# A change to a kernel

A Trainium2 kernel in Tile for eight cores. Each change is traced through the code before it is run; then its result is given, and at the end why.

## The inputs

From the reference program:

~~~python
D_MODEL = 1024
BATCH = 1
SEQ = 256
DEPTH = 1
GRID_W = 64
CTX_LEN = 256
EPS = 1e-6
RET_HEADS = 4
RET_QK_DIM = 256
RET_V_DIM = 512
RET_CHUNK = 128
ATTN_HEADS = 8
ATTN_KV_HEADS = 2
ATTN_HEAD_DIM = 128
Q_BLOCK = 128
ROPE_THETA = 10000.0
N_EXPERTS = 32
TOP_K = 4
EXPERT_FF = 1024
SWIGLU_LIMIT = 7.0
SWIGLU_ALPHA = 1.702
RET_QK_W = RET_HEADS * RET_QK_DIM
RET_V_W = RET_HEADS * RET_V_DIM
ATTN_Q_W = ATTN_HEADS * ATTN_HEAD_DIM
ATTN_KV_W = ATTN_KV_HEADS * ATTN_HEAD_DIM
IN_SIZES = (RET_QK_W, RET_QK_W, RET_V_W, RET_V_W, ATTN_Q_W, ATTN_KV_W, ATTN_KV_W, D_MODEL, D_MODEL)
IN_WIDTH = sum(IN_SIZES)
kernel_name = 'hybrid_retention_gqa_moe_diffusion_block'
_drawn_inputs = setup_float32
def setup_float32(seed: int = 0) -> dict:
    key = jax.random.key(0)
    ks = jax.random.split(key, 24)
    f32 = jnp.float32
    def nrm(k, shape, scale):
        return jax.random.normal(k, shape, f32) * scale
    base = -np.log1p(-2.0 ** (-5.0 - np.arange(RET_HEADS)))
    raw = jnp.asarray(np.log(np.expm1(base)).astype(np.float32))
    return {
        'x': nrm(ks[0], (BATCH, SEQ, D_MODEL), 1.0),
        'c': nrm(ks[1], (BATCH, D_MODEL), 1.0),
        'ctx': nrm(ks[2], (BATCH, CTX_LEN, D_MODEL), 1.0),
        'c_ctx': nrm(ks[3], (D_MODEL,), 1.0),
        'norm1': 1.0 + nrm(ks[4], (DEPTH, D_MODEL), 0.01),
        'norm2': 1.0 + nrm(ks[5], (DEPTH, D_MODEL), 0.01),
        'w_ada': nrm(ks[6], (DEPTH, D_MODEL, 6 * D_MODEL), 0.5 * D_MODEL ** -0.5),
        'b_ada': nrm(ks[7], (DEPTH, 6 * D_MODEL), 0.01),
        'w_in': nrm(ks[8], (DEPTH, D_MODEL, IN_WIDTH), D_MODEL ** -0.5),
        'ret_decay_f': raw + nrm(ks[9], (DEPTH, RET_HEADS), 0.05),
        'ret_decay_b': raw + nrm(ks[10], (DEPTH, RET_HEADS), 0.05),
        'attn_q_norm': 1.0 + nrm(ks[11], (DEPTH, ATTN_HEAD_DIM), 0.01),
        'attn_k_norm': 1.0 + nrm(ks[12], (DEPTH, ATTN_HEAD_DIM), 0.01),
        'w_ret_o': nrm(ks[13], (DEPTH, RET_V_W, D_MODEL), RET_V_W ** -0.5),
        'w_attn_o': nrm(ks[14], (DEPTH, ATTN_Q_W, D_MODEL), ATTN_Q_W ** -0.5),
        'w_out': nrm(ks[15], (DEPTH, D_MODEL, D_MODEL), D_MODEL ** -0.5),
        'w_router': nrm(ks[16], (DEPTH, D_MODEL, N_EXPERTS), D_MODEL ** -0.5),
        'b_router': nrm(ks[17], (DEPTH, N_EXPERTS), 0.01),
        'w_exp_in': nrm(ks[18], (DEPTH, N_EXPERTS, D_MODEL, 2 * EXPERT_FF), D_MODEL ** -0.5),
        'b_exp_in': nrm(ks[19], (DEPTH, N_EXPERTS, 2 * EXPERT_FF), 0.01),
        'w_exp_out': nrm(ks[20], (DEPTH, N_EXPERTS, EXPERT_FF, D_MODEL), EXPERT_FF ** -0.5),
        'b_exp_out': nrm(ks[21], (DEPTH, N_EXPERTS, D_MODEL), 0.01),
    }
def setup_float32(seed=0):
    import zlib
    import numpy as np
    out = dict(_drawn_inputs(seed))
    spreads = {}
    factors = {'norm1': 7.471,
     'norm2': 3.955,
     'b_ada': 3.001,
     'attn_q_norm': 8.0,
     'attn_k_norm': 8.0,
     'b_router': 21.897,
     'b_exp_in': 21.419,
     'b_exp_out': 64.0}
    for name, (base, spread) in spreads.items():
        noise = np.random.default_rng([zlib.crc32(name.encode()), seed]).standard_normal(out[name].shape)
        drawn = base * np.exp(spread * noise) if base else spread * noise
        out[name] = __import__('jax').numpy.asarray(drawn.astype(out[name].dtype))
    for name, factor in factors.items():
        out[name] = (out[name] * factor).astype(out[name].dtype)
    return out
def setup_inputs():
    return {k: jnp.asarray(v).astype(jnp.bfloat16) for k, v in setup_float32(0).items()}
~~~

## The kernel

This version passes the check below. Parts that the changes do not touch are left out, as marked.

~~~python
import math
import numpy as np
import ml_dtypes
import concourse.bass as bass
from concourse import mybir
BF = mybir.dt.bfloat16
F32 = mybir.dt.float32
AF = mybir.ActivationFunctionType
OP = mybir.AluOpType
AX = mybir.AxisListType
ET = mybir.EngineType
G8 = [list(range(8))]
EIGHT = ("core_a", "core_b", "hbm")
EPS = 1e-6
CAP = 64
def input_shard_spec():
    return {
# ... lines 18 to 20 left out
        "b_exp_out": (None, None, EIGHT),
        "w_ret_o": (None, None, EIGHT),
        "w_attn_o": (None, None, EIGHT),
        "w_out": (None, None, EIGHT),
        "ret_decay_f": (None, ("core_a", "core_b")),
        "ret_decay_b": (None, ("core_a", "core_b")),
    }
def _consts():
# ... lines 29 to 37 left out
    rows = np.arange(4); cols = np.arange(64)
    cR = np.cos(fr[:, None] * rows); sR = sg[:, None] * np.sin(fr[:, None] * rows)
    cC = np.cos(fr[:, None] * cols); sC = sg[:, None] * np.sin(fr[:, None] * cols)
    fa = f32[k % 32]
    sga = np.where((k % 64) < 32, -1.0, 1.0)
    iota = np.broadcast_to(np.arange(64)[None, :], (128, 64))
    b = np.concatenate([ident, p64, p32, upper, iota, cR, sR, cC, sC], axis=1)
# ... lines 45 to 56 left out
C_CR, C_SR, C_CC, C_SC, C_END = 576, 580, 584, 648, 712
def kernel(tc, ins, outs):
    nc = tc.nc
    pe, act, dve, pool, sp = nc.tensor, nc.scalar, nc.vector, nc.gpsimd, nc.sync
    pid = nc.sync.partition_id()
    pidv = nc.vector.partition_id()
    consts = nc.inline_tensor(_consts(), name="kconst")
    rconst = nc.inline_tensor(_rope_attn(), name="rconst")
    x_d, ctx_d = ins["x"][0], ins["ctx"][0]
    wada, wi = ins["w_ada"][0], ins["w_in"][0]
    def evac_eng(i):
        return dve if i % 2 == 0 else act
    def copy(i, out, in_):
        if i % 2 == 0:
            dve.tensor_copy(out=out, in_=in_)
        else:
            act.copy(out=out, in_=in_)
    def affine(i, out, in_, scale, bias):
        if i % 2 == 0:
            dve.tensor_scalar(out=out, in0=in_, scalar1=scale, scalar2=bias, op0=OP.mult, op1=OP.add)
        else:
            act.activation(out=out, in_=in_, func=AF.Identity, scale=scale, bias=bias)
    def allgather(o, i, pat, stream):
        with tc.collective(replica_groups=G8, shared_outs=[o], sems=1, stream=stream) as cc:
            inc = cc.remote_dma_broadcast_einops(o, i, remote_sem=cc.sems[0], repeat=pat)
# ... lines 82 to 88 stand in the diff
    def small(shape, name, dt=F32):
        return ap_.tile(shape, dt, name=name)
    def T(shape, name, tag, dt=F32, bufs=1):
        return ap_.tile(shape, dt, name=name, tag=tag, bufs=bufs)
    EU = [(e, u) for e in range(4) for u in range(3)]
    wt = {}
    def load_unit(e, u, pl, tag):
        t = pl.tile([128, 8192], BF, name=f"w_{e}_{u}", tag=tag)
        wt[e, u] = t
        for k in range(8):
            if u < 2:
                src = ins["w_exp_in"][0, e, k * 128:(k + 1) * 128, :].rearrange("p (g h f) -> p g h f", g=2, h=2)[:, :, u, :]
                sp.dma_start(out=t[:, k * 1024:(k + 1) * 1024].rearrange("p (g f) -> p g f", g=2), in_=src)
            else:
                sp.dma_start(out=t[:, k * 1024:(k + 1) * 1024], in_=ins["w_exp_out"][0, e, k * 128:(k + 1) * 128, :])
    def rsqrt(out, in_, scale):
        act.activation(out=out, in_=in_, func=AF.Ln, scale=scale, bias=epst[:])
        act.activation(out=out, in_=out, func=AF.Exp, scale=-0.5)
    def sigmoid(out, in_):
        act.activation(out=out, in_=in_, func=AF.Exp, scale=-1.0)
        act.activation(out=out, in_=out, func=AF.Ln, bias=1.0)
        act.activation(out=out, in_=out, func=AF.Exp, scale=-1.0)
    ms = tc.manual_schedule(engines={ET.PE, ET.Activation, ET.DVE, ET.SP})
    ms.__enter__()
    act.add_instruction(mybir.InstLoadActFuncSet(name=nc.get_next_instruction_name(), act_func_set_id=6, engine=ET.Activation, ins=[], outs=[]))
# ... lines 114 to 137 stand in the diff
    dve.memset(ones_b[:], 1.0)
    dve.memset(onesf2[:], 1.0)
    th = small([128, 8, 2], "th")
    sigmoid(th[:], cs[:])
    scb = small([128, 8, 2, 2], "scb", BF)
    dve.tensor_tensor(out=th[:], in0=th[:], in1=cs[:], op=OP.mult)
    dve.tensor_copy(out=scb[:, :, 0, :], in_=th[:])
    dve.tensor_tensor(out=scb[:, :, 1, :], in0=th[:], in1=scb[:, :, 0, :], op=OP.subtract)
    pm = ps([128, 2, 2, 2])
    for m in range(2):
        for k in range(8):
            pe.matmul(pm[:, m], lhsT=wa1[:, k, m * 128:(m + 1) * 128], rhs=scb[:, k], start=k == 0, stop=k == 7)
    m1 = small([128, 2, 2], "m1")
    m1h = small([128, 2, 2], "m1h")
    dve.tensor_tensor(out=m1h[:], in0=pm[:, :, 0, :], in1=ba1[:].unsqueeze(2).broadcast_to([128, 2, 2]), op=OP.add)
    dve.tensor_tensor(out=m1[:], in0=pm[:, :, 1, :], in1=m1h[:], op=OP.add)
    m1a = small([128, 8, 4], "m1a")
    allgather(m1a[:], m1[:].rearrange("p a b -> p (a b)"), "R p f -> S p R f", "mod1")
    wv = ap_.tile([128, 8, 384], BF, name="wv", tag="wv")
    dve.memset(wv[:, 0, 0:1], 0.0)
    def wload(name, off, w, tile_=None, c0=0):
        t = tile_ if tile_ is not None else ap_.tile([128, 8, w], BF, name=name, tag=name)
        sp.dma_start(out=t[:, :, c0:c0 + w], in_=wi[:, bass.ds(off, w)].rearrange("(k p) f -> p k f", p=128))
        return t
# ... lines 162 to 172 stand in the diff
    sp.dma_start(out=rca[:], in_=rconst[:, :])
    wqa = wload("wqa", 6144 + pid * 128, 128)
    wk = wload("wk", 1024 + head * 256, 256)
    wq = wload("wq", head * 256, 256)
# ... lines 177 to 190 stand in the diff
        pool.tensor_tensor(out=dst[:].rearrange("p (r c) -> p r c", r=4),
                           in0=rca[:, c0:c0 + 4].unsqueeze(2).broadcast_to([128, 4, 64]),
                           in1=rca[:, c0 + 4:c0 + 68].unsqueeze(1).broadcast_to([128, 4, 64]), op=OP.mult)
    ss = small([128, 4], "ss")
    rs = small([128, 4], "rs")
    hT = ap_.tile([128, 8, 512], BF, name="hT", tag="hT")
    hL = ap_.tile([128, 8, 512], BF, name="hL", tag="hL")
    dg = T([128, 4, 2, 128], "dg", "sT", BF)
    for v in range(2):
        sq = T([128, 1024], "sq", "rn", BF, 2)
        act.activation(out=sq[:], in_=xs[:, 2 * v, :], func=AF.Square, accum_out=ss[:, 2 * v:2 * v + 1])
        sq = T([128, 1024], "sq", "rn", BF, 2)
        dve.scalar_tensor_tensor(out=sq[:], in0=xs[:, 2 * v + 1, :], scalar=1.0, in1=xs[:, 2 * v + 1, :], op0=OP.mult,
                                 op1=OP.mult, accum_out=ss[:, 2 * v + 1:2 * v + 2])
        rsqrt(rs[:, 2 * v:2 * v + 2], ss[:, 2 * v:2 * v + 2], 1.0 / 1024)
        for u in (2 * v, 2 * v + 1):
            dve.tensor_scalar(out=dg[:, u, 0, :], in0=ident, scalar1=rs[:, u:u + 1], scalar2=None, op0=OP.mult)
            dve.scalar_tensor_tensor(out=dg[:, u, 1, :], in0=ident, scalar=rs[:, u:u + 1], in1=dg[:, u, 0, :],
                                     op0=OP.mult, op1=OP.subtract)
    pts = {}
    for v in range(2):
        for k2 in range(4):
            pt = pts[v, k2] = ps([128, 2, 256])
            for k in range(2):
                for t in range(2):
                    for l in range(2):
# ... lines 217 to 224 stand in the diff
                             in1=n1[:].unsqueeze(2).broadcast_to([128, 8, 2]), op0=OP.add, op1=OP.mult)
    for v in range(2):
        b = 1 - v
# ... lines 228 to 242 stand in the diff
        o = ps([128, cols.stop - cols.start])
        for k in range(8):
            pe.matmul(o[:], lhsT=w[:, k, m0:m0 + 128], rhs=hT[:, k, cols], start=k == 0, stop=k == 7)
        return o
    def proj2(w, cols):
        o = ps([128, cols.stop - cols.start])
        for i, h in enumerate((hT, hL)):
            for k in range(8):
                pe.matmul(o[:], lhsT=w[:, k, :], rhs=h[:, k, cols], start=i + k == 0, stop=i + k == 8)
        return o
    v = ap_.tile([128, 4, 384], BF, name="v")
    def vproj(t):
        o = ps([128, 384])
        for k in range(8):
            pe.matmul(o[:], lhsT=hT[:, k, t * 128:(t + 1) * 128], rhs=wv[:, k, :], start=k == 0, stop=k == 7)
        dve.tensor_copy(out=v[:, t, :], in_=o[:])
    kaT = small([128, 512], "kaT")
    qaT = small([128, 256], "qaT")
# ... lines 261 to 267 stand in the diff
        pn = ps([128, n])
        pe.matmul(pn[:], lhsT=onesf2[:], rhs=s2[:], start=True, stop=True)
        r = T([128, n], "rn", "rn", F32, 2)
        rsqrt(r[:], pn[:], 1.0 / 128)
        dve.scalar_tensor_tensor(out=outt, in0=o[:], scalar=qkn[:, col:col + 1], in1=r[:], op0=OP.mult, op1=OP.mult)
    def rope_attn(src, dst):
        pr = ps([128, 256])
        pe.matmul(pr[:], lhsT=p32f[:], rhs=src, start=True, stop=True)
        t1 = T([128, 256], "rp1", "rp1", F32, 2)
        t2 = T([128, 256], "rp2", "rp2", F32, 2)
        pool.tensor_tensor(out=t1[:], in0=src, in1=cA[:], op=OP.mult)
        dve.tensor_tensor(out=t2[:], in0=pr[:], in1=sA[:], op=OP.mult)
        dve.tensor_tensor(out=dst, in0=t1[:], in1=t2[:], op=OP.add)
    kT = T([128, 2, 512], "kT", "kT", BF)
    qT = T([128, 2, 256], "qT", "qT", BF)
    def kproj(a):
        o = proj(wk, a * 128, ALL)
        kr = T([128, 256], "kr", "kr", BF, 4)
        act.copy(out=kr[:], in_=o[:, 256:512])
        act.copy(out=kT[:, a, 0:256], in_=o[:, 0:256])
        return kr
    def qproj(a):
        o = proj(wq, a * 128, X)
        qr = T([128, 256], "qr", "kr", BF, 4)
        act.copy(out=qr[:], in_=o[:])
        return qr
    def rope_ret(src, dst, a):
        pr = ps([128, 256])
        pe.matmul(pr[:], lhsT=cst[:, C_P64:C_P64 + 128], rhs=src[:], start=True, stop=True)
        t1 = T([128, 256], "rp1", "rp1", F32, 2)
        t2 = T([128, 256], "rp2", "rp2", F32, 2)
        if a == 0:
            c = cst[:, C_CR:C_CR + 4].unsqueeze(2).broadcast_to([128, 4, 64])
            s = cst[:, C_SR:C_SR + 4].unsqueeze(2).broadcast_to([128, 4, 64])
        else:
            c = cst[:, C_CC:C_CC + 64].unsqueeze(1).broadcast_to([128, 4, 64])
            s = cst[:, C_SC:C_SC + 64].unsqueeze(1).broadcast_to([128, 4, 64])
        v4 = lambda z: z.rearrange("p (r c) -> p r c", r=4)
        pool.tensor_tensor(out=v4(t1[:]), in0=v4(src[:]), in1=c, op=OP.mult)
        dve.tensor_tensor(out=v4(t2[:]), in0=v4(pr[:]), in1=s, op=OP.mult)
# ... lines 308 to 317 stand in the diff
    s2q = square(oq, 256)
    qknorm(s2k, ok, 512, 1, kan[:])
    k0 = kproj(0)
    qknorm(s2q, oq, 256, 0, qan[:])
    k1 = kproj(1)
    pool.tensor_copy(out=kaT[:, 0:256], in_=kan[:, 0:256])
    rope_attn(kan[:, 256:512], kaT[:, 256:512])
    q0 = qproj(0)
    rope_attn(qan[:], qaT[:])
# ... lines 327 to 355 stand in the diff
        o = ps([128, 256])
        for a in range(2):
            pe.matmul(o[:], lhsT=kT[:, a, kt * 128:(kt + 1) * 128], rhs=qT[:, a, :], start=a == 0, stop=a == 1)
        dve.tensor_tensor(out=sT[:, kt, :], in0=o[:], in1=D[:, kt, :], op=OP.mult)
    def scores(qt):
        o = ps([128, 512])
        pe.matmul(o[:], lhsT=qaT[:, qt * 128:(qt + 1) * 128], rhs=kaT[:], start=True, stop=True)
        mx = small([128, 1], f"mx{qt}")
        dve.reduce_max(out=mx[:], in_=o[:], axis=AX.X)
        dve.tensor_scalar(out=mx[:], in0=mx[:], scalar1=-sc, scalar2=None, op0=OP.mult)
        P = T([128, 512], "P", "rn", F32, 2)
# ... lines 367 to 373 stand in the diff
        pt = ps([128, 4, 128], BF)
        for kt in range(4):
            pe.transpose(pt[:, kt, :], Pb[:, kt * 128:(kt + 1) * 128], ident)
        act.copy(out=PT[:, :, qt * 128:(qt + 1) * 128], in_=pt[:])
    PT = T([128, 4, 256], "PT", "wqa", BF)
    pay = T([128, 3, 256], "pay", "wka", BF)
    for kt in range(4):
        ret_scores(kt)
    Pb0 = scores(0)
    oT = ps([128, 2, 256])
    for a in range(2):
        for kt in range(4):
            pe.matmul(oT[:, a, :], lhsT=v[:, kt, a * 128:(a + 1) * 128], rhs=sT[:, kt, :], start=kt == 0, stop=kt == 3)
    osq = ap_.tile([128, 2, 256], BF, name="osq")
    act.activation(out=osq[:], in_=oT[:], func=AF.Square)
    Pb1 = scores(1)
    pq = ps([128, 256])
    for a in range(2):
        pe.matmul(pq[:], lhsT=ones_b[:], rhs=osq[:, a, :], start=a == 0, stop=a == 1)
    sq1 = T([1, 256], "sq1", "qan")
    dve.tensor_copy(out=sq1[:], in_=pq[0:1, :])
# ... lines 395 to 401 stand in the diff
        sigmoid(tg[:], o[:])
        dve.tensor_tensor(out=sg[:, a, :], in0=tg[:], in1=o[:], op=OP.mult)
        dve.tensor_tensor(out=og[:, a, :], in0=oT[:, a, :], in1=sg[:, a, :], op=OP.mult)
    gproj(0)
    ptrans(0, Pb0)
    gproj(1)
    ptrans(1, Pb1)
    oa = ps([128, 256])
# ... lines 410 to 415 stand in the diff
    dve.reduce_sum(out=sqs[:], in_=own.rearrange("p r f -> p f r"), axis=AX.X)
    pb = ps([128, 256])
    pe.matmul(pb[:], lhsT=ones_f, rhs=sqs[:], start=True, stop=True)
# ... lines 419 to 487 stand in the diff
        pe.matmul(pR[:], lhsT=wro[:, i, :], rhs=RA[i % 2][:, i // 2, :], start=i == 0, stop=i == 15)
# ... lines 489 to 527 stand in the diff
        inc += cc.remote_dma_broadcast_einops(lpA[:], lp[:].rearrange("p t f -> p (t f)"), remote_sem=cc.sems[0],
# ... lines 529 to 570 stand in the diff
            dve.tensor_scalar(out=S[:, t, e, :], in0=io64, scalar1=posn[:, t, e:e + 1], scalar2=mof[:, t, e:e + 1],
# ... lines 572 to 595 stand in the diff
        pe.transpose(o[:, t * 128:(t + 1) * 128], cb[:, t, :], ident)
    dve.tensor_copy(out=combT[:], in_=o[:])
# ... lines 598 to 615 stand in the diff
    dve.memset(one64[:], 1.0)
    for e in range(4):
        if e == 1:
            load_unit(3, 2, wp, "u0")
        hs = slice(e * CAP, (e + 1) * CAP)
        gl = mp.tile([128, 8, CAP], BF, name="gl", tag="gl", bufs=2)
        for u in range(2):
            w1 = wt[e, u][:].rearrange("p (k g f) -> p k g f", k=8, g=2)
            pa = pm_.tile([128, 2, 4, CAP], F32, name="pa", tag="pa", bufs=2)
            for g in range(2):
                for f in range(4):
                    f0 = g * 1024 + (u * 4 + f) * 128
                    pe.matmul(pa[:, g, f, :], lhsT=b1[32 * e:32 * e + 1, f0:f0 + 128], rhs=one64[32 * e:32 * e + 1, :],
                              start=True, stop=False)
                    for k in range(8):
                        pe.matmul(pa[:, g, f, :], lhsT=w1[:, k, g, f * 128:(f + 1) * 128], rhs=hG[:, k, hs],
                                  start=False, stop=k == 7)
            gt = mp.tile([128, 4, CAP], F32, name="gt", tag="gt", bufs=2)
            sgm = mp.tile([128, 4, CAP], F32, name="sgm", tag="sgm", bufs=2)
            ut = mp.tile([128, 4, CAP], F32, name="ut", tag="ut", bufs=2)
            dve.tensor_scalar(out=gt[:], in0=pa[:, 0], scalar1=7.0, scalar2=None, op0=OP.min)
            act.activation(out=sgm[:], in_=gt[:], func=AF.Tanh, scale=1.702 / 2)
            dve.tensor_scalar(out=ut[:], in0=pa[:, 1], scalar1=7.0, scalar2=-7.0, op0=OP.min, op1=OP.max)
            dve.scalar_tensor_tensor(out=ut[:], in0=ut[:], scalar=1.0, in1=gt[:], op0=OP.add, op1=OP.mult)
            dve.scalar_tensor_tensor(out=gl[:, u * 4:(u + 1) * 4, :], in0=sgm[:], scalar=1.0, in1=ut[:], op0=OP.add,
                                     op1=OP.mult)
        w2 = wt[e, 2][:].rearrange("p (k f) -> p k f", k=8)
        po = pm_.tile([CAP, 2, 512], F32, name="po", tag="po")
# ... lines 644 to 646 left out
        oe = mp.tile([CAP, 2, 512], BF, name="oe", tag="oe", bufs=2)
        for n in range(2):
            copy(n, oe[:, n, :], po[:, n, :])
            for t in range(2):
                pe.matmul(pY[:, t, n * 512:(n + 1) * 512], lhsT=SWT[:, e, t * 128:(t + 1) * 128], rhs=oe[:, n, :],
                          start=e == 0, stop=e == 3)
    ys = wp2.tile([128, 8, 2, 128], BF, name="ys", tag="u6")
# ... lines 654 to 656 left out
    yr = wp2.tile([128, 8, 256], BF, name="yr", tag="u7")
    with tc.collective(replica_groups=G8, shared_outs=[yr[:]], sems=1, stream="fin") as cc:
        inc = cc.remote_dma_broadcast_einops(yr[:], ys[:].rearrange("p s t f -> p s (t f)"), remote_sem=cc.sems[0],
                                             rearrange="R p S f -> S p R f")
        cc.wait_inc(cc.sems[0], inc, acquire=[yr[:]])
    pf = pm_.tile([128, 2, 128], F32, name="pf", tag="pa", bufs=2)
    for r in range(8):
        pe.matmul(pf[:], lhsT=idk[:], rhs=yr[:, r, :], start=r == 0, stop=r == 7)
    fo = mp.tile([128, 2, 128], F32, name="fo")
    fb = mp.tile([128, 2, 128], BF, name="fb")
    dve.tensor_tensor(out=fo[:], in0=pf[:], in1=g2b, op=OP.mult)
    dve.tensor_tensor(out=fb[:], in0=fo[:], in1=xb[:], op=OP.add)
    fA = wp2.tile([128, 2, 8, 128], BF, name="fA", tag="u8")
    with tc.collective(replica_groups=G8, shared_outs=[fA[:]], sems=1, stream="out") as cc:
        inc = cc.remote_dma_broadcast_einops(fA[:], fb[:], remote_sem=cc.sems[0], repeat="R p t f -> S p t R f")
        cc.wait_inc(cc.sems[0], inc, acquire=[fA[:]])
# ... lines 673 to 679 stand in the diff
~~~

## The check

Each version is built for the chip and then run in the instruction-level simulator with its race detector on. The run must end, and the outputs must be finite and agree with the reference within bounds. A version can fail by a data race, a semaphore race, a deadlock, NaN or inf, wrong values, a read of memory that it has not written, or a refusal by the build. The simulator fills memory that was never written with NaN and refuses most reads of bytes that still belong to an earlier tile. Tile gives a tile its slot at its first write; tiles of one tag take their slots in the order in which the code first writes them, while other ready work may be reordered; a deadlock over slots is found when the kernel is built.

## Change 1, to the kernel above

~~~diff
--- before.py
+++ after.py
@@ -82,7 +82,8 @@
             cc.wait_inc(cc.sems[0], inc, acquire=[o])
     kp = tc.alloc_tile_pool(name="keep", bufs=1)
     wp = tc.alloc_tile_pool(name="wexp", bufs=1)
-    ap_ = tc.alloc_tile_pool(name="attn", bufs=1)
+    lt = tc.alloc_tile_pool(name="late", bufs=1)
+    ap_ = tc.alloc_tile_pool(name="attn", bufs=1, side="right")
     pp = tc.alloc_tile_pool(name="ps1", bufs=8, space=bass.MemoryType.PSUM)
     def ps(shape, dt=F32):
         return pp.tile(shape, dt, tag="p", name="p")
@@ -114,24 +115,27 @@
     cs = ap_.tile([128, 8, 2], BF, name="cs")
     wa1 = ap_.tile([128, 8, 256], BF, name="wa1", tag="wa1")
     ba1 = ap_.tile([128, 2], BF, name="ba1")
-    cst = ap_.tile([128, C_END], BF, name="cst")
+    cst = lt.tile([128, C_END], BF, name="cst")
     xs = ap_.tile([128, 4, 1024], BF, name="xs", tag="xs")
     n1 = ap_.tile([128, 8], BF, name="n1")
+    dec = ap_.tile([128, 2], BF, name="dec")
     sp.dma_start(out=cs[:, :, 0], in_=ins["c"][0, :].rearrange("(p k) -> p k", p=128))
     act.dma_start(out=cs[:, :, 1], in_=ins["c_ctx"][:].rearrange("(p k) -> p k", p=128))
     sp.dma_start(out=wa1[:], in_=wada[:, bass.ds(pid * 256, 256)].rearrange("(p k) f -> p k f", p=128))
     sp.dma_start(out=ba1[:], in_=ins["b_ada"][0, bass.ds(pid * 256, 256)].rearrange("(m p) -> p m", p=128))
+    sp.dma_start(out=dec[:, 0:1], in_=ins["ret_decay_f"][0, :].partition_broadcast(128))
+    sp.dma_start(out=dec[:, 1:2], in_=ins["ret_decay_b"][0, :].partition_broadcast(128))
     act.dma_start(out=cst[:], in_=consts[:, :])
     sp.dma_start(out=xs[:, 0:2, :], in_=ctx_d[:, :].rearrange("(t p) f -> p t f", p=128))
-    act.dma_start(out=n1[:], in_=ins["norm1"][0, :].rearrange("(k p) -> p k", p=128))
     sp.dma_start(out=xs[:, 2:4, :], in_=x_d[:, :].rearrange("(t p) f -> p t f", p=128))
+    sp.dma_start(out=n1[:], in_=ins["norm1"][0, :].rearrange("(k p) -> p k", p=128))
     ident = cst[:, C_ID:C_ID + 128]
     epst = small([128, 1], "epst")
     lsc = small([128, 1], "lsc")
-    ones_b = ap_.tile([128, 128], BF, name="ones_b")
-    onesf2 = ap_.tile([128, 128], F32, name="onesf2")
+    ones_b = lt.tile([128, 128], BF, name="ones_b")
+    onesf2 = lt.tile([128, 128], F32, name="onesf2")
     ones_f = onesf2[0:1, :]
-    identf = ap_.tile([128, 128], F32, name="identf")
+    identf = lt.tile([128, 128], F32, name="identf")
     p32f = ap_.tile([128, 128], F32, name="p32f")
     dve.memset(epst[:], EPS)
     dve.memset(lsc[:], math.log(1.0 / 16.0))
@@ -162,11 +166,8 @@
     head = pid // 2
     wload("wv", 2048 + pid * 256, 256, wv, 0)
     wload("wva", 7424 + (pid // 4) * 128, 128, wv, 256)
-    dec = ap_.tile([128, 2], BF, name="dec")
     qkn = ap_.tile([128, 2], BF, name="qkn")
     rca = ap_.tile([128, 136], F32, name="rca")
-    sp.dma_start(out=dec[:, 0:1], in_=ins["ret_decay_f"][0, :].partition_broadcast(128))
-    sp.dma_start(out=dec[:, 1:2], in_=ins["ret_decay_b"][0, :].partition_broadcast(128))
     wka = wload("wka", 7168 + (pid // 4) * 128, 128)
     sp.dma_start(out=qkn[:, 0:1], in_=ins["attn_q_norm"][0, :].rearrange("(p o) -> p o", o=1))
     sp.dma_start(out=qkn[:, 1:2], in_=ins["attn_k_norm"][0, :].rearrange("(p o) -> p o", o=1))
@@ -177,14 +178,47 @@
     wg = wload("wg", 4096 + pid * 256, 256)
     wgr = wload("wgr", 7680 + pid * 128, 128)
     wga = wload("wga", 8704 + pid * 128, 128)
-    wro = ap_.tile([128, 16, 128], BF, name="wro")
+    wro = lt.tile([128, 16, 128], BF, name="wro", tag="wro")
     sp.dma_start(out=wro[:], in_=ins["w_ret_o"][0].rearrange("(k p) f -> p k f", p=128))
-    wao = ap_.tile([128, 8, 128], BF, name="wao")
+    wao = lt.tile([128, 8, 128], BF, name="wao", tag="wao")
     sp.dma_start(out=wao[:], in_=ins["w_attn_o"][0].rearrange("(k p) f -> p k f", p=128))
+    ex = small([128, 2], "ex")
+    lg = small([128, 2], "lg")
+    act.activation(out=ex[:], in_=dec[:], func=AF.Exp)
+    act.activation(out=lg[:], in_=ex[:], func=AF.Ln, bias=1.0)
+    io = T([128, 256], "io", "io")
+    pool.iota(io[:], pattern=[[1, 256]], base=0, channel_multiplier=-1, allow_small_or_imprecise_dtypes=True)
+    nlg = small([128, 2], "nlg")
+    dve.tensor_scalar(out=nlg[:], in0=lg[:], scalar1=-1.0, scalar2=None, op0=OP.mult)
+    D = ap_.tile([128, 4, 256], BF, name="D")
+    for kt in range(2):
+        df = T([128, 256], f"df{kt}", "df")
+        db = T([128, 256], f"db{kt}", "db")
+        dve.tensor_scalar(out=df[:], in0=io[:], scalar1=256.0 - kt * 128, scalar2=None, op0=OP.add)
+        dve.tensor_scalar(out=db[:], in0=io[:], scalar1=-1.0, scalar2=256.0 + kt * 128, op0=OP.mult, op1=OP.add)
+        act.activation(out=df[:], in_=df[:], func=AF.Exp, scale=nlg[:, 0:1], bias=lsc[:])
+        act.activation(out=db[:], in_=db[:], func=AF.Exp, scale=nlg[:, 1:2], bias=lsc[:])
+        pool.tensor_tensor(out=D[:, kt, :], in0=df[:], in1=db[:], op=OP.add)
+    for kt in range(2):
+        df = T([128, 256], f"dg{kt}", "df")
+        db = T([128, 256], f"dh{kt}", "db")
+        dve.tensor_scalar(out=df[:], in0=io[:], scalar1=-128.0 * kt, scalar2=0.0, op0=OP.add, op1=OP.max)
+        dve.tensor_scalar(out=db[:], in0=io[:], scalar1=-128.0 * kt, scalar2=0.0, op0=OP.add, op1=OP.min)
+        dve.tensor_scalar(out=df[:], in0=df[:], scalar1=nlg[:, 0:1], scalar2=None, op0=OP.mult)
+        dve.scalar_tensor_tensor(out=df[:], in0=db[:], scalar=lg[:, 1:2], in1=df[:], op0=OP.mult, op1=OP.add)
+        act.activation(out=D[:, 2 + kt, :], in_=df[:], func=AF.Exp, bias=lsc[:])
+    wou = lt.tile([128, 8, 128], BF, name="wou")
+    sp.dma_start(out=wou[:], in_=ins["w_out"][0].rearrange("(k p) f -> p k f", p=128))
+    wr = lt.tile([128, 8, 32], BF, name="wr")
+    sp.dma_start(out=wr[:], in_=ins["w_router"][0].rearrange("(k p) f -> p k f", p=128))
+    brb = lt.tile([128, 32], BF, name="brb")
+    sp.dma_start(out=brb[:], in_=ins["b_router"][0, :].partition_broadcast(128))
+    n2 = lt.tile([128, 8], BF, name="n2")
+    sp.dma_start(out=n2[:], in_=ins["norm2"][0, :].rearrange("(k p) -> p k", p=128))
+    b2 = lt.tile([32, 128], BF, name="b2")
+    sp.dma_start(out=b2[:], in_=ins["b_exp_out"][0])
     pool.tensor_copy(out=identf[:], in_=ident)
     pool.tensor_copy(out=p32f[:], in_=cst[:, C_P32:C_P32 + 128])
-    io = T([128, 256], "io", "io")
-    pool.iota(io[:], pattern=[[1, 256]], base=0, channel_multiplier=-1, allow_small_or_imprecise_dtypes=True)
     cA = T([128, 256], "cA", "cA")
     sA = T([128, 256], "sA", "sA")
     for dst, c0 in ((cA, 0), (sA, 68)):
@@ -217,8 +251,6 @@
                         pe.matmul(pt[:, k, t * 128:(t + 1) * 128],
                                   lhsT=xs[:, v * 2 + t, (k2 * 2 + k) * 128:(k2 * 2 + k + 1) * 128],
                                   rhs=dg[:, v * 2 + t, l, :], start=l == 0, stop=l == 1)
-    xo = small([128, 2, 128], "xo")
-    dve.tensor_copy(out=xo[:], in_=xs[:, 2:4, bass.ds(pidv * 128, 128)])
     m1v = m1a[:].rearrange("p r (a b) -> p (r a) b", a=2)
     a1 = small([128, 8, 2], "a1")
     dve.scalar_tensor_tensor(out=a1[:], in0=m1v[:, 8:16, :], scalar=1.0,
@@ -228,15 +260,23 @@
         cols = slice(v * 256, v * 256 + 256)
         for k2 in range(4):
             pt = pts[v, k2]
-            hf = T([128, 2, 256], "hf", "rn", F32, 2)
+            hf = T([128, 2, 256], "hf", "hf", F32, 3)
             for k in range(2):
                 kk = k2 * 2 + k
                 act.activation(out=hT[:, kk, cols], in_=pt[:, k, :], func=AF.Identity, scale=a1[:, kk, b:b + 1],
                                bias=m1v[:, kk, b:b + 1])
                 dve.tensor_scalar(out=hf[:, k, :], in0=pt[:, k, :], scalar1=a1[:, kk, b:b + 1],
                                   scalar2=m1v[:, kk, b:b + 1], op0=OP.mult, op1=OP.add)
-            pool.tensor_tensor(out=hL[:, k2 * 2:k2 * 2 + 2, cols], in0=hf[:], in1=hT[:, k2 * 2:k2 * 2 + 2, cols],
-                               op=OP.subtract)
+            (dve if k2 % 2 else pool).tensor_tensor(out=hL[:, k2 * 2:k2 * 2 + 2, cols], in0=hf[:],
+                                                    in1=hT[:, k2 * 2:k2 * 2 + 2, cols], op=OP.subtract)
+    xo = lt.tile([128, 2, 128], F32, name="xo")
+    dve.tensor_copy(out=xo[:], in_=xs[:, 2:4, bass.ds(pidv * 128, 128)])
+    wa2 = ap_.tile([128, 8, 512], BF, name="wa2", tag="xs")
+    ba2 = ap_.tile([128, 4], BF, name="ba2")
+    sp.dma_start(out=wa2[:], in_=wada[:, bass.ds(2048 + pid * 512, 512)].rearrange("(p k) f -> p k f", p=128))
+    sp.dma_start(out=ba2[:], in_=ins["b_ada"][0, bass.ds(2048 + pid * 512, 512)].rearrange("(m p) -> p m", p=128))
+    for i in range(4):
+        load_unit(*EU[i], wp, f"u{i}")
     X = slice(256, 512)
     ALL = slice(0, 512)
     def proj(w, m0, cols):
@@ -261,7 +301,7 @@
     kan = T([128, 512], "kan", "kan")
     qan = T([128, 256], "qan", "qan")
     def square(o, n):
-        s2 = T([128, n], "s2", "s2", F32, 2)
+        s2 = T([128, n], "s2", "s2", F32, 1)
         act.activation(out=s2[:], in_=o[:], func=AF.Square)
         return s2
     def qknorm(s2, o, n, col, outt):
@@ -308,10 +348,6 @@
         dve.tensor_tensor(out=dst, in0=t1[:], in1=t2[:], op=OP.add)
     vproj(0)
     vproj(1)
-    ex = small([128, 2], "ex")
-    lg = small([128, 2], "lg")
-    act.activation(out=ex[:], in_=dec[:], func=AF.Exp)
-    act.activation(out=lg[:], in_=ex[:], func=AF.Ln, bias=1.0)
     ok = proj2(wka, ALL)
     s2k = square(ok, 512)
     oq = proj2(wqa, X)
@@ -327,29 +363,10 @@
     q1 = qproj(1)
     rope_ret(k0, kT[:, 0, 256:512], 0)
     rope_ret(k1, kT[:, 1, 256:512], 1)
-    nlg = small([128, 2], "nlg")
-    dve.tensor_scalar(out=nlg[:], in0=lg[:], scalar1=-1.0, scalar2=None, op0=OP.mult)
-    D = T([128, 4, 256], "D", "wa1")
-    for kt in range(2):
-        df = T([128, 256], f"df{kt}", "df")
-        db = T([128, 256], f"db{kt}", "db")
-        dve.tensor_scalar(out=df[:], in0=io[:], scalar1=256.0 - kt * 128, scalar2=None, op0=OP.add)
-        dve.tensor_scalar(out=db[:], in0=io[:], scalar1=-1.0, scalar2=256.0 + kt * 128, op0=OP.mult, op1=OP.add)
-        act.activation(out=df[:], in_=df[:], func=AF.Exp, scale=nlg[:, 0:1], bias=lsc[:])
-        act.activation(out=db[:], in_=db[:], func=AF.Exp, scale=nlg[:, 1:2], bias=lsc[:])
-        pool.tensor_tensor(out=D[:, kt, :], in0=df[:], in1=db[:], op=OP.add)
     vproj(2)
     rope_ret(q0, qT[:, 0, :], 0)
     vproj(3)
     rope_ret(q1, qT[:, 1, :], 1)
-    for kt in range(2):
-        df = T([128, 256], f"dg{kt}", "df")
-        db = T([128, 256], f"dh{kt}", "db")
-        dve.tensor_scalar(out=df[:], in0=io[:], scalar1=-128.0 * kt, scalar2=0.0, op0=OP.add, op1=OP.max)
-        dve.tensor_scalar(out=db[:], in0=io[:], scalar1=-128.0 * kt, scalar2=0.0, op0=OP.add, op1=OP.min)
-        dve.tensor_scalar(out=df[:], in0=df[:], scalar1=nlg[:, 0:1], scalar2=None, op0=OP.mult)
-        dve.scalar_tensor_tensor(out=df[:], in0=db[:], scalar=lg[:, 1:2], in1=df[:], op0=OP.mult, op1=OP.add)
-        act.activation(out=D[:, 2 + kt, :], in_=df[:], func=AF.Exp, bias=lsc[:])
     sc = 128 ** -0.5
     sT = T([128, 4, 256], "sTm", "sT", BF)
     def ret_scores(kt):
@@ -367,7 +384,7 @@
         sm = small([128, 1], f"sm{qt}")
         act.activation(out=P[:], in_=o[:], func=AF.Exp, scale=sc, bias=mx[:], accum_out=sm[:])
         dve.reciprocal(out=sm[:], in_=sm[:])
-        Pb = T([128, 512], "Pb", "Pb", BF, 2)
+        Pb = T([128, 512], "Pb", ("df", "db")[qt], BF)
         dve.tensor_scalar(out=Pb[:], in0=P[:], scalar1=sm[:], scalar2=None, op0=OP.mult)
         return Pb
     def ptrans(qt, Pb):
@@ -395,7 +412,7 @@
     sqa = ap_.tile([1, 8, 256], F32, name="sqa", tag="hL")
     allgather(sqa[:], sq1[:], "R p f -> S p R f", "sq")
     sg = T([128, 2, 256], "sg", "kan")
-    og = T([128, 2, 256], "og", "s2", F32, 2)
+    og = T([128, 2, 256], "og", "s2", F32, 1)
     def gproj(a):
         o = proj(wg, a * 128, X)
         tg = T([128, 256], "tg", "rp1", F32, 2)
@@ -410,6 +427,19 @@
     for kt in range(4):
         pe.matmul(oa[:], lhsT=v[:, kt, 256:384], rhs=PT[:, kt, :], start=kt == 0, stop=kt == 3)
     act.copy(out=pay[:, 2, :], in_=oa[:])
+    sgr = lt.tile([128, 256], F32, name="sgr")
+    sga = lt.tile([128, 256], F32, name="sga")
+    for w, dst in ((wgr, sgr), (wga, sga)):
+        sigmoid(dst[:], proj(w, 0, X)[:])
+    pm2 = ps([128, 4, 2])
+    for m in range(4):
+        for k in range(8):
+            pe.matmul(pm2[:, m], lhsT=wa2[:, k, m * 128:(m + 1) * 128], rhs=scb[:, k, :, 0], start=k == 0, stop=k == 7)
+    m2 = small([128, 4], "m2")
+    dve.tensor_tensor(out=m2[:], in0=pm2[:, :, 0], in1=ba2[:], op=OP.add)
+    dve.tensor_tensor(out=m2[:], in0=m2[:], in1=pm2[:, :, 1], op=OP.add)
+    m2a = lt.tile([128, 8, 4], F32, name="m2a")
+    allgather(m2a[:], m2[:], "R p f -> S p R f", "mod2")
     sqs = T([1, 256], "sqs", "sA")
     base = (pidv // 2) * 2
     own = sqa[:, bass.ds(base, 2), :]
@@ -419,69 +449,45 @@
     rr = T([128, 256], "rr", "cA")
     rsqrt(rr[:], pb[:], 1.0 / 512)
     dve.tensor_tensor(out=pay[:, 0:2, :], in0=og[:], in1=rr[:].unsqueeze(1).broadcast_to([128, 2, 256]), op=OP.mult)
-    RA = [ap_.tile([128, 8, 256], BF, name=f"RA{a}", tag=t) for a, t in enumerate(("wv", "wk", "wq"))]
+    RA = [lt.tile([128, 8, 256], BF, name=f"RA{a}", tag=f"RA{a}") for a in range(3)]
     with tc.collective(replica_groups=G8, shared_outs=[r[:] for r in RA], sems=1, stream="ra") as cc:
         inc = 0
         for a in range(3):
             inc += cc.remote_dma_broadcast_einops(RA[a][:], pay[:, a, :], remote_sem=cc.sems[0], repeat="R p f -> S p R f")
         cc.wait_inc(cc.sems[0], inc, acquire=[r[:] for r in RA])
-    sgr = ap_.tile([128, 256], F32, name="sgr")
-    sga = ap_.tile([128, 256], F32, name="sga")
-    for w, dst in ((wgr, sgr), (wga, sga)):
-        sigmoid(dst[:], proj(w, 0, X)[:])
-    wa2 = ap_.tile([128, 8, 512], BF, name="wa2", tag="xs")
-    ba2 = ap_.tile([128, 4], BF, name="ba2")
-    sp.dma_start(out=wa2[:], in_=wada[:, bass.ds(2048 + pid * 512, 512)].rearrange("(p k) f -> p k f", p=128))
-    sp.dma_start(out=ba2[:], in_=ins["b_ada"][0, bass.ds(2048 + pid * 512, 512)].rearrange("(m p) -> p m", p=128))
-    wou = ap_.tile([128, 8, 128], BF, name="wou")
-    sp.dma_start(out=wou[:], in_=ins["w_out"][0].rearrange("(k p) f -> p k f", p=128))
-    wr = ap_.tile([128, 8, 32], BF, name="wr")
-    sp.dma_start(out=wr[:], in_=ins["w_router"][0].rearrange("(k p) f -> p k f", p=128))
-    brb = ap_.tile([128, 32], BF, name="brb")
-    sp.dma_start(out=brb[:], in_=ins["b_router"][0, :].partition_broadcast(128))
-    n2 = ap_.tile([128, 8], BF, name="n2")
-    sp.dma_start(out=n2[:], in_=ins["norm2"][0, :].rearrange("(k p) -> p k", p=128))
-    b2 = ap_.tile([32, 128], BF, name="b2")
-    sp.dma_start(out=b2[:], in_=ins["b_exp_out"][0])
-    b1 = kp.tile([128, 2048], BF, name="b1")
+    ap_.release()
+    wp2 = tc.alloc_tile_pool(name="wexp2", bufs=1, side="right", reuse_waits="tile")
+    kq = tc.alloc_tile_pool(name="keep2", bufs=1, side="right", reuse_waits="tile")
+    for i in range(4, 9):
+        load_unit(*EU[i], wp2, f"u{i}")
+    b1 = kq.tile([128, 2048], BF, name="b1")
     for e in range(4):
         sp.dma_start(out=b1[32 * e:32 * e + 1, :], in_=ins["b_exp_in"][0, e:e + 1, :])
-    for i in range(5):
-        load_unit(*EU[i], wp, f"u{i}")
-    pm2 = ps([128, 4, 2])
-    for m in range(4):
-        for k in range(8):
-            pe.matmul(pm2[:, m], lhsT=wa2[:, k, m * 128:(m + 1) * 128], rhs=scb[:, k, :, 0], start=k == 0, stop=k == 7)
-    m2 = small([128, 4], "m2")
-    dve.tensor_tensor(out=m2[:], in0=pm2[:, :, 0], in1=ba2[:], op=OP.add)
-    dve.tensor_tensor(out=m2[:], in0=m2[:], in1=pm2[:, :, 1], op=OP.add)
-    m2a = ap_.tile([128, 8, 4], F32, name="m2a")
-    allgather(m2a[:], m2[:], "R p f -> S p R f", "mod2")
     m2v = m2a[:].rearrange("p r m -> p (r m)")
     sh2 = m2v[:, 8:16]
     a2 = kp.tile([128, 8], F32, name="a2")
     dve.scalar_tensor_tensor(out=a2[:], in0=m2v[:, 16:24], scalar=1.0, in1=n2[:], op0=OP.add, op1=OP.mult)
     gb = kp.tile([128, 2, 128], F32, name="gb")
     for i, b0 in enumerate((0, 24)):
-        dgm = small([128, 128], f"dg_{i}")
-        gc = small([128, 1], f"gc_{i}")
+        dgm = lt.tile([128, 128], F32, name=f"dg_{i}")
+        gc = lt.tile([128, 1], F32, name=f"gc_{i}")
         dve.tensor_copy(out=gc[:], in_=m2v[:, bass.ds(pidv + b0, 1)])
         dve.tensor_scalar(out=dgm[:], in0=identf[:], scalar1=gc[:], scalar2=None, op0=OP.mult)
         pg = ps([128, 128])
         pe.matmul(pg[:], lhsT=onesf2[:], rhs=dgm[:], start=True, stop=True)
         act.copy(out=gb[:, i, :], in_=pg[:])
-    a2own = small([128, 1], "a2own")
+    a2own = lt.tile([128, 1], F32, name="a2own")
     dve.tensor_copy(out=a2own[:], in_=a2[:, bass.ds(pidv, 1)])
-    wro_own = small([128, 32], "wro_own", BF)
+    wro_own = lt.tile([128, 32], BF, name="wro_own")
     dve.tensor_copy(out=wro_own[:], in_=wr[:, bass.ds(pidv, 1), :].rearrange("p o f -> p (o f)"))
-    wrs = ap_.tile([128, 32], F32, name="wrs")
+    wrs = lt.tile([128, 32], F32, name="wrs")
     dve.tensor_scalar(out=wrs[:], in0=wro_own[:], scalar1=a2own[:], scalar2=None, op0=OP.mult)
-    shb = ap_.tile([128, 8, 128], BF, name="shb", tag="rn", bufs=2)
+    shb = lt.tile([128, 8, 128], BF, name="shb")
     dve.tensor_copy(out=shb[:], in_=sh2.unsqueeze(2).broadcast_to([128, 8, 128]))
     pc = ps([128, 32])
     for k in range(8):
         pe.matmul(pc[:], lhsT=shb[:, k, :], rhs=wr[:, k, :], start=k == 0, stop=k == 7)
-    cvec = ap_.tile([128, 32], F32, name="cvec")
+    cvec = lt.tile([128, 32], F32, name="cvec")
     dve.tensor_tensor(out=cvec[:], in0=pc[:], in1=brb[:], op=OP.add)
     pR = ps([128, 256])
     for i in range(16):
@@ -489,39 +495,39 @@
     pA = ps([128, 256])
     for i in range(8):
         pe.matmul(pA[:], lhsT=wao[:, i, :], rhs=RA[2][:, i, :], start=i == 0, stop=i == 7)
-    y1 = ap_.tile([128, 256], F32, name="y1", tag="rp1", bufs=2)
-    y2 = ap_.tile([128, 256], F32, name="y2", tag="rp2", bufs=2)
+    y1 = lt.tile([128, 256], F32, name="y1")
+    y2 = lt.tile([128, 256], F32, name="y2")
     dve.tensor_tensor(out=y1[:], in0=pR[:], in1=sgr[:], op=OP.mult)
     dve.tensor_tensor(out=y2[:], in0=pA[:], in1=sga[:], op=OP.mult)
-    yb = ap_.tile([128, 256], BF, name="yb")
+    yb = lt.tile([128, 256], BF, name="yb")
     dve.tensor_tensor(out=yb[:], in0=y1[:], in1=y2[:], op=OP.add)
-    yA = ap_.tile([128, 8, 256], BF, name="yA", tag="hT")
+    yA = lt.tile([128, 8, 256], BF, name="yA")
     allgather(yA[:], yb[:], "R p f -> S p R f", "y")
     px = ps([128, 2, 128])
     for t in range(2):
         for k in range(8):
             pe.matmul(px[:, t, :], lhsT=yA[:, k, t * 128:(t + 1) * 128], rhs=wou[:, k, :], start=k == 0, stop=k == 7)
-    x2 = ap_.tile([128, 2, 128], F32, name="x2", tag="io")
-    x2b = ap_.tile([128, 2, 128], BF, name="x2b")
+    x2 = lt.tile([128, 2, 128], F32, name="x2")
+    x2b = lt.tile([128, 2, 128], BF, name="x2b")
     dve.tensor_tensor(out=x2[:], in0=px[:], in1=gb[:, 0:1, :].broadcast_to([128, 2, 128]), op=OP.mult)
     dve.tensor_tensor(out=x2[:], in0=x2[:], in1=xo[:], op=OP.add)
     act.copy(out=x2b[:], in_=x2[:])
-    lp = ap_.tile([128, 2, 33], F32, name="lp")
-    for t in range(2):
-        sqx = ap_.tile([128, 128], F32, name="sqx", tag="sqx", bufs=2)
+    lp = lt.tile([128, 2, 33], F32, name="lp")
+    for t in range(2):
+        sqx = lt.tile([128, 128], F32, name="sqx", tag="sqx", bufs=2)
         dve.scalar_tensor_tensor(out=sqx[:], in0=x2[:, t, :], scalar=1.0, in1=x2[:, t, :], op0=OP.mult, op1=OP.mult,
                                  accum_out=lp[:, t, 32:33])
     ptx = ps([128, 2, 128])
     for t in range(2):
         pe.transpose(ptx[:, t, :], x2[:, t, :], identf[:])
-    x2T = ap_.tile([128, 2, 128], F32, name="x2T", tag="qT")
+    x2T = lt.tile([128, 2, 128], F32, name="x2T")
     act.copy(out=x2T[:], in_=ptx[:])
     pl = ps([128, 2, 32])
     for t in range(2):
         pe.matmul(pl[:, t, :], lhsT=x2T[:, t, :], rhs=wrs[:], start=True, stop=True)
     dve.tensor_copy(out=lp[:, :, 0:32], in_=pl[:])
-    x2A = ap_.tile([128, 8, 256], BF, name="x2A", tag="wg")
-    lpA = ap_.tile([128, 8, 66], F32, name="lpA", tag="kT")
+    x2A = lt.tile([128, 8, 256], BF, name="x2A", tag="wro")
+    lpA = lt.tile([128, 8, 66], F32, name="lpA", tag="wao")
     with tc.collective(replica_groups=G8, shared_outs=[x2A[:], lpA[:]], sems=1, stream="x2") as cc:
         inc = cc.remote_dma_broadcast_einops(x2A[:], x2b[:].rearrange("p t f -> p (t f)"), remote_sem=cc.sems[0],
                                              repeat="R p f -> S p R f")
@@ -529,42 +535,42 @@
                                               repeat="R p f -> S p R f")
         cc.wait_inc(cc.sems[0], inc, acquire=[x2A[:], lpA[:]])
     ms.__exit__(None, None, None)
-    lsum = ap_.tile([128, 2, 33], F32, name="lsum")
+    lsum = lt.tile([128, 2, 33], F32, name="lsum")
     dve.reduce_sum(out=lsum[:].rearrange("p t f -> p (t f)"), in_=lpA[:].rearrange("p r f -> p f r"), axis=AX.X)
-    rs2 = ap_.tile([128, 2], F32, name="rs2")
+    rs2 = lt.tile([128, 2], F32, name="rs2")
     rsqrt(rs2[:], lsum[:, :, 32], 1.0 / 1024)
-    lgt = ap_.tile([128, 2, 32], F32, name="lgt")
-    comb = ap_.tile([128, 2, 32], F32, name="comb")
-    mask = ap_.tile([128, 2, 32], BF, name="mask")
+    lgt = lt.tile([128, 2, 32], F32, name="lgt")
+    comb = lt.tile([128, 2, 32], F32, name="comb")
+    mask = lt.tile([128, 2, 32], BF, name="mask")
     for t in range(2):
         dve.scalar_tensor_tensor(out=lgt[:, t, :], in0=lsum[:, t, 0:32], scalar=rs2[:, t:t + 1], in1=cvec[:],
                                  op0=OP.mult, op1=OP.add)
-        m8 = ap_.tile([128, 8], F32, name=f"m8_{t}")
+        m8 = lt.tile([128, 8], F32, name=f"m8_{t}")
         dve.max(out=m8[:], in_=lgt[:, t, :])
         dve.tensor_scalar(out=mask[:, t, :], in0=lgt[:, t, :], scalar1=m8[:, 3:4], scalar2=None, op0=OP.is_ge)
-        nm = ap_.tile([128, 2], F32, name=f"nm_{t}")
+        nm = lt.tile([128, 2], F32, name=f"nm_{t}")
         dve.tensor_scalar(out=nm[:, 0:1], in0=m8[:, 0:1], scalar1=-1.0, scalar2=None, op0=OP.mult)
-        e_ = ap_.tile([128, 32], F32, name=f"e_{t}")
+        e_ = lt.tile([128, 32], F32, name=f"e_{t}")
         act.activation(out=e_[:], in_=lgt[:, t, :], func=AF.Exp, bias=nm[:, 0:1])
         dve.scalar_tensor_tensor(out=e_[:], in0=e_[:], scalar=1.0, in1=mask[:, t, :], op0=OP.mult, op1=OP.mult,
                                  accum_out=nm[:, 1:2])
         dve.reciprocal(out=nm[:, 1:2], in_=nm[:, 1:2])
         dve.tensor_scalar(out=comb[:, t, :], in0=e_[:], scalar1=nm[:, 1:2], scalar2=None, op0=OP.mult)
-    mo = ap_.tile([128, 2, 4], BF, name="mo")
+    mo = lt.tile([128, 2, 4], BF, name="mo")
     dve.tensor_copy(out=mo[:], in_=mask[:, :, bass.ds(pidv * 4, 4)])
-    co = ap_.tile([128, 2, 4], F32, name="co")
+    co = lt.tile([128, 2, 4], F32, name="co")
     dve.tensor_scalar(out=co[:], in0=comb[:, :, bass.ds(pidv * 4, 4)], scalar1=0.5, scalar2=None, op0=OP.mult)
     pp_ = ps([128, 2, 4])
     up = cst[:, C_UP:C_UP + 128]
     pe.matmul(pp_[:, 0, :], lhsT=up, rhs=mo[:, 0, :], start=True, stop=True)
     pe.matmul(pp_[:, 1, :], lhsT=up, rhs=mo[:, 1, :], start=True, stop=False)
     pe.matmul(pp_[:, 1, :], lhsT=ones_b[:], rhs=mo[:, 0, :], start=False, stop=True)
-    posn = ap_.tile([128, 2, 4], F32, name="posn")
+    posn = lt.tile([128, 2, 4], F32, name="posn")
     dve.tensor_copy(out=posn[:], in_=pp_[:])
-    mof = ap_.tile([128, 2, 4], F32, name="mof")
+    mof = lt.tile([128, 2, 4], F32, name="mof")
     dve.tensor_copy(out=mof[:], in_=mo[:])
-    S = ap_.tile([128, 2, 4, CAP], BF, name="S", tag="df")
-    SW = ap_.tile([128, 2, 4, CAP], BF, name="SW", tag="db")
+    S = lt.tile([128, 2, 4, CAP], BF, name="S")
+    SW = lt.tile([128, 2, 4, CAP], BF, name="SW")
     io64 = cst[:, C_IO:C_IO + CAP]
     for t in range(2):
         for e in range(4):
@@ -572,24 +578,24 @@
                               op0=OP.is_equal, op1=OP.mult)
             dve.tensor_scalar(out=SW[:, t, e, :], in0=io64, scalar1=posn[:, t, e:e + 1], scalar2=co[:, t, e:e + 1],
                               op0=OP.is_equal, op1=OP.mult)
-    x2n = ap_.tile([128, 8, 2, 128], BF, name="x2n", tag="wa1")
+    x2n = lt.tile([128, 8, 2, 128], BF, name="x2n", tag="RA0")
     x2Av = x2A[:].rearrange("p r (t f) -> p r t f", t=2)
     for t in range(2):
         dve.tensor_scalar(out=x2n[:, :, t, :], in0=x2Av[:, :, t, :], scalar1=rs2[:, t:t + 1], scalar2=None, op0=OP.mult)
-    hG = kp.tile([128, 8, 4 * CAP], BF, name="hG")
+    hG = kq.tile([128, 8, 4 * CAP], BF, name="hG")
     for k in range(8):
         o = ps([128, 4 * CAP])
         for t in range(2):
             pe.matmul(o[:], lhsT=x2n[:, k, t, :], rhs=S[:, t, :, :].rearrange("p e c -> p (e c)"), start=t == 0, stop=t == 1)
         affine(k, hG[:, k, :], o[:], a2[:, k:k + 1], sh2[:, k:k + 1])
-    SWT = kp.tile([CAP, 4, 256], BF, name="SWT")
+    SWT = kq.tile([CAP, 4, 256], BF, name="SWT")
     for e in range(4):
         o = ps([CAP, 256], BF)
         for t in range(2):
             pe.transpose(o[:, t * 128:(t + 1) * 128], SW[:, t, e, :], ident)
         copy(e, SWT[:, e, :], o[:])
-    combT = ap_.tile([32, 256], BF, name="combT")
-    cb = ap_.tile([128, 2, 32], BF, name="cb")
+    combT = lt.tile([32, 256], BF, name="combT")
+    cb = lt.tile([128, 2, 32], BF, name="cb")
     dve.tensor_copy(out=cb[:], in_=comb[:])
     o = ps([32, 256], BF)
     for t in range(2):
@@ -598,18 +604,18 @@
     pb2 = ps([128, 2, 128])
     for t in range(2):
         pe.matmul(pb2[:, t, :], lhsT=combT[:, t * 128:(t + 1) * 128], rhs=b2[:], start=True, stop=True)
-    xb = kp.tile([128, 2, 128], F32, name="xb")
+    xb = kq.tile([128, 2, 128], F32, name="xb")
     g2b = gb[:, 1:2, :].broadcast_to([128, 2, 128])
     dve.tensor_tensor(out=xb[:], in0=pb2[:], in1=g2b, op=OP.mult)
     dve.tensor_tensor(out=xb[:], in0=xb[:], in1=x2[:], op=OP.add)
     idk = kp.tile([128, 128], BF, name="idk")
     pool.tensor_copy(out=idk[:], in_=ident)
     pp.release()
-    ap_.release()
+    lt.release()
     mp = tc.alloc_tile_pool(name="moe", bufs=1, reuse_waits="tile")
-    wp2 = tc.alloc_tile_pool(name="wexp2", bufs=1, reuse_waits="tile")
-    for i in range(5, 11):
-        load_unit(*EU[i], wp2, f"u{i}")
+    wp3 = tc.alloc_tile_pool(name="wexp3", bufs=1, reuse_waits="tile")
+    for i in range(9, 11):
+        load_unit(*EU[i], wp3, f"u{i}")
     pm_ = tc.alloc_tile_pool(name="ps2", bufs=1, space=bass.MemoryType.PSUM)
     pY = pm_.tile([128, 2, 1024], F32, name="pY")
     one64 = mp.tile([128, CAP], BF, name="one64")
@@ -673,7 +679,9 @@
     for t in range(2):
         (sp if t == 0 else act).dma_start(out=outs[0][0, t * 128:(t + 1) * 128, :], in_=fA[:, t].rearrange("p r f -> p (r f)"))
     pm_.release()
-    wp2.release()
+    wp3.release()
     mp.release()
     wp.release()
     kp.release()
+    kq.release()
+    wp2.release()
~~~

### Trace

1. The diff, in order.
 - Pools: a new left pool `lt`; `ap_` moves to `side="right"`.
 - Start: `cst`, `ones_b`, `onesf2`, `identf` move to `lt`; the `dec` loads move earlier and the `n1` load moves from ACT to SP.
 - The decay code (`ex`, `lg`, `io`, `nlg`, `D`) moves ahead of the norms. `D` gets its own slot; `wro`, `wao`, `wou`, `wr`, `brb`, `n2`, `b2` go to `lt`.
 - `xo` goes to `lt`, after the hT loop; `hf` gets tag "hf" with 3 buffers; half of the subtracts go to DVE. `wa2`, `ba2` and units 0 to 3 load there.
 - `s2` and `og` drop to one buffer; `Pb` takes tags "df" and "db".
 - `sgr`, `sga`, `m2` and `m2a` come before the `RA` collective, and `RA` gets its own tags.
 - `ap_.release()` comes right after that collective; `wp2` and `kq` open on the right; units 4 to 8 and `b1` load.
 - Everything later goes to `lt`, `kq` or `kp`; `x2A`, `lpA`, `x2n` reuse tags "wro", "wao", "RA0"; `wp3` takes units 9 and 10; the final releases change.

2. Space before the release, in bytes per partition with 32-byte padding.
 - `wp`: 4 x 16384 = 65536. `kp`: 32 + 1024 + 256 = 1312.
 - `lt`: 1440 (`cst`) + 1280 (ones and identity) + 6208 (wro, wao) + 2912 (wou, wr, brb, n2, b2) + 1024 (xo) + 2176 (sgr, sga, m2a) + 12288 (RA) = 27328. From `dg_0` through `cvec` adds 3488, `y1` through `x2T` 10528, and `lsum` to `cb` 4160: 45504.
 - `ap_`: start tiles through `m1a` 13312, `wv` 6144, `qkn` and `rca` 576, the other weights 20480, decay tiles 5216, `cA`/`sA` 2048, `ss`/`rs` 64, `hT`/`hL` 16384, `sT` 2048, `rn` 4096, `a1` 64, `hf` 6144, `ba2` 32, and attention tiles 21664. Total 98272.
 - The sum is 210624. The Trainium skill gives 224 KiB less a 16 KiB descriptor carveout, 212992. It fits by 2368.
 - After the release the right side holds 5 x 16384 plus 11264, which is less than `ap_` held.

3. Does `s2` with one buffer lock up? ACT issues `square(ok)`, then `square(oq)`, whose slot needs the PE read of `s2k` in `qknorm`. PE order is proj2 of wka, proj2 of wqa, then `pn` for k. That `pn` needs `s2k` and a PSUM slot, and nothing from the second square. So PE passes, ACT resumes, and `rsqrt` follows on ACT. `og` is first written in `gproj(0)`, after both `pn` matmuls. No cycle.

4. Do "df"/"db" rotate soundly? First writes run df0, df1, dg0, dg1, then `Pb` for qt=0; "db" has db0, db1, dh0, dh1, then `Pb` for qt=1. Each df and db of the first loop is read by the Pool add into `D`; the last dg1 is read by the ACT Exp into `D[:, 3, :]`. All precede the scores on their engines or carry a dependency. A `Pb` is 512 x 2 = 1024 bytes, equal to df. `PT` via `ptrans` reads each once, and no second user of the tag follows.

5. `D` inputs: `dec` is loaded by two DMAs before Exp; `lg` = Ln(ex + 1); `lsc` is a DVE memset; `io` comes from the Pool iota, now ahead of the first df. Pool reads df and db in SBUF only. All have writers under those names.

6. hT loop: `hf` at k2=0 and 2 goes to Pool, at 1 and 3 to DVE. Operands are SBUF, all starting at partition 0, so the different-quadrant hazard does not arise. `hT` halves come from ACT before the subtract. Three slots rotate over eight trips, each freed by its subtract. `wa2` on tag "xs" waits for the `xo` copy and the transposing matmuls, all earlier in their queues.

7. Reused `lt` tags: `x2A` (4096) follows `wro` (4096), last read by the 16 matmuls of `pR`. `lpA` (2112) follows `wao` (2048); the tag takes the maximum, 2112. `x2n` follows `RA0`, read in `pR`. In `pR`, i runs 0 to 15 with RA[0] and RA[1] alternating; i=15 reads RA[1][:, 7, :]. These close on dependencies.

8. Which `ap_` names are read after `ap_.release()`? `m2v`, `n2`, `identf`, `onesf2`, `wr`, `brb`, `wro`, `wao`, `RA`, `wou`, `sgr`, `sga`, `xo`, `b2`, `cst`, `ones_b` are now `lt`. `scb`, `wa2`, `ba2`, `m2` are consumed before it. That leaves helpers with captured tiles. `sigmoid` uses only the literal 1.0. `rsqrt` has `bias=epst[:]`, and `epst = small([128, 1], "epst")` stands unchanged, with `small` returning `ap_.tile(...)`.

9. Is `rsqrt` called after the release? Yes: `rsqrt(rs2[:], lsum[:, :, 32], 1.0 / 1024)`, after the x2 collective and after `ms.__exit__`. No printed line defines `epst` again. So ACT reads four bytes per partition of a tile whose pool was released long before.

10. Who owns those bytes? `epst` is among the first tiles of `ap_`: cs 32, wa1 4096, ba1 32, xs 8192, n1 and dec come first, about 12.4 KiB from the pool's start. If both pools pack from the same right edge, the first `wp2` unit of 16384 bytes covers that offset. `load_unit(*EU[4], wp2, "u4")` writes it with bf16 expert weights, well ahead of the last `rsqrt`.

11. Could ordering save the read? If the slot release counts accessors traced after the pool release, the unit 4 load would wait for `rs2`. That wait makes SP idle; `rs2` needs `lpA`, PE, DVE and ACT work, none of which reads units 4 to 8 or `b1`. Then the access would be sound and merely late. The printed lines do not decide whether a released pool still tracks such a reader.

12. Forecast. Space, tags, decay math and the single-buffer squares close. The one fault is the read of `epst` in the final `rsqrt` after `ap_` is gone and `wp2` lies over it. The likeliest report is a read of bytes that belong to another tile. A race report, a stall against the unit 4 load, or a builder refusal rank below it, with a pass if the late reader holds the slot.

Verdict before the run: it reads memory that it has not written, or goes out of bounds (chance of passing: 27 in 100).

### Result

The version passed the check.

## Why change 1 passed

A near version was refused by the build:

~~~text
ValueError: Not enough space for pool "attn" with 105.96875 kb per partition, max_allocated=0 in MemoryType.SB. There was 96.125 kb per partition left
Pool allocated at kernel.py:107
~~~

From that version to this one (the hunks that bear on the fault; one other is left out):

~~~diff
--- before.py
+++ after.py
@@ -181,5 +181,5 @@
     wro = lt.tile([128, 16, 128], BF, name="wro", tag="wro")
     sp.dma_start(out=wro[:], in_=ins["w_ret_o"][0].rearrange("(k p) f -> p k f", p=128))
-    wao = lt.tile([128, 8, 128], BF, name="wao")
+    wao = lt.tile([128, 8, 128], BF, name="wao", tag="wao")
     sp.dma_start(out=wao[:], in_=ins["w_attn_o"][0].rearrange("(k p) f -> p k f", p=128))
     ex = small([128, 2], "ex")
@@ -208,8 +208,4 @@
         dve.scalar_tensor_tensor(out=df[:], in0=db[:], scalar=lg[:, 1:2], in1=df[:], op0=OP.mult, op1=OP.add)
         act.activation(out=D[:, 2 + kt, :], in_=df[:], func=AF.Exp, bias=lsc[:])
-    wa2 = ap_.tile([128, 8, 512], BF, name="wa2")
-    ba2 = ap_.tile([128, 4], BF, name="ba2")
-    sp.dma_start(out=wa2[:], in_=wada[:, bass.ds(2048 + pid * 512, 512)].rearrange("(p k) f -> p k f", p=128))
-    sp.dma_start(out=ba2[:], in_=ins["b_ada"][0, bass.ds(2048 + pid * 512, 512)].rearrange("(m p) -> p m", p=128))
     wou = lt.tile([128, 8, 128], BF, name="wou")
     sp.dma_start(out=wou[:], in_=ins["w_out"][0].rearrange("(k p) f -> p k f", p=128))
@@ -278,4 +272,10 @@
     xo = lt.tile([128, 2, 128], F32, name="xo")
     dve.tensor_copy(out=xo[:], in_=xs[:, 2:4, bass.ds(pidv * 128, 128)])
+    wa2 = ap_.tile([128, 8, 512], BF, name="wa2", tag="xs")
+    ba2 = ap_.tile([128, 4], BF, name="ba2")
+    sp.dma_start(out=wa2[:], in_=wada[:, bass.ds(2048 + pid * 512, 512)].rearrange("(p k) f -> p k f", p=128))
+    sp.dma_start(out=ba2[:], in_=ins["b_ada"][0, bass.ds(2048 + pid * 512, 512)].rearrange("(m p) -> p m", p=128))
+    for i in range(4):
+        load_unit(*EU[i], wp, f"u{i}")
     X = slice(256, 512)
     ALL = slice(0, 512)
@@ -385,5 +385,5 @@
         act.activation(out=P[:], in_=o[:], func=AF.Exp, scale=sc, bias=mx[:], accum_out=sm[:])
         dve.reciprocal(out=sm[:], in_=sm[:])
-        Pb = T([128, 512], "Pb", "Pb", BF, 2)
+        Pb = T([128, 512], "Pb", ("df", "db")[qt], BF)
         dve.tensor_scalar(out=Pb[:], in0=P[:], scalar1=sm[:], scalar2=None, op0=OP.mult)
         return Pb
@@ -528,5 +528,5 @@
     dve.tensor_copy(out=lp[:, :, 0:32], in_=pl[:])
     x2A = lt.tile([128, 8, 256], BF, name="x2A", tag="wro")
-    lpA = lt.tile([128, 8, 66], F32, name="lpA")
+    lpA = lt.tile([128, 8, 66], F32, name="lpA", tag="wao")
     with tc.collective(replica_groups=G8, shared_outs=[x2A[:], lpA[:]], sems=1, stream="x2") as cc:
         inc = cc.remote_dma_broadcast_einops(x2A[:], x2b[:].rearrange("p t f -> p (t f)"), remote_sem=cc.sems[0],
~~~

It passes on space and on order. The near version asked 105.96875 KiB (108512 bytes) for pool "attn" with 98432 left. Two edits cut the pool: `wa2` with `tag="xs"` gives up its own 8192 bytes, and `Pb` on `("df", "db")[qt]` drops two 1024-byte buffers. That leaves 98272 bytes. Sharing `tag="wao"` between `wao` (2048) and `lpA` (2112) takes 2048 off `lt`, so 100480 are left and the spare is 2208.

The sharing needs order. `dve.tensor_copy(out=xo[:], in_=xs[:, 2:4, ...])`, the last reader of `xs`, stands before the first write of `wa2`. The `pA` matmuls read `wao` before the collective fills `lpA`, and the Exps and adds of the decay code read "df" and "db" before the scores write `Pb`.

The riskiest access is `rsqrt(rs2[:], ...)`, which reads `epst` from `ap_` after `ap_.release()` is written. The rule is Tile's: a tile's release depends on all its accessors, so a new tile over those bytes waits for that read. The calculation of `rs2` uses none of units 4 to 8 nor `b1`, so no data cycle shows. The pass fits this rule but does not prove it, since the run does not show which tile lies over `epst`.

On a chip. No chip run of this version is shown, and a pass in the simulator leaves that open.

The trace in hindsight. Step 12 went wrong. Step 11 held the right answer, "If the slot release counts accessors traced after the pool release", then left it undecided, and step 12 ranked the failure first. Tile's tile-by-tile release, which depends on every accessor of the tile, speaks for the sound branch, and the pass agrees with it; the line `ap_.release()` marks a place in the code, not the time the bytes change hands.

Step 10 assumed that `epst` lies under `u4`. The tiles named there add to 12416 bytes, 12.125 KiB, not 12.4. If the pool's tiles run upward from its low end, `epst` would sit 85856 bytes below the right edge. `wp2` covers 81920, so the bytes would fall in `kq`, inside `hG`, whose writes already depend on `rs2`. This placement is likely only; the printed lines do not fix it.

Step 2's "fits by 2368" should be 2208 by the message's figure of space left; the 160 bytes between them are not explained by printed lines. Its 98272 for `ap_` is exactly the message's 108512 less the 10240 bytes that the two edits cut.

To carry over. When a pool's release moves ahead of a late reader such as a helper's captured constant, check whether the tile release counts that reader, and whether the reader needs any write that then waits for it. When tiles are put on a shared tag to save space, check that the old tile's last read is written before the new tile's first write, or that it needs nothing that waits for that write.
